# A change to a kernel

A Trainium2 kernel in Tile. Each change is traced through the code before it is run; then its result is given, and at the end why.

## The inputs

From the reference program:

~~~python
D_MODEL = 1024
BATCH = 1
SEQ = 512
DEPTH = 1
GRID_W = 64
HEAD_DIM = 64
N_Q_HEADS = 8
N_KV_HEADS = 2
Q_PER_KV = N_Q_HEADS // N_KV_HEADS
ATTN_WIDTH = N_Q_HEADS * HEAD_DIM
KV_WIDTH = N_KV_HEADS * HEAD_DIM
Q_BLOCK = 128
ROPE_THETA = 10000.0
AXIAL_DIM = HEAD_DIM // 2
SSD_D_INNER = D_MODEL
SSD_HEADDIM = 64
SSD_HEADS = SSD_D_INNER // SSD_HEADDIM
SSD_GROUPS = 2
SSD_HEADS_PER_GROUP = SSD_HEADS // SSD_GROUPS
SSD_STATE = 128
CONV_K = 5
CHUNK = 128
CONV_CH = SSD_D_INNER + 2 * SSD_GROUPS * SSD_STATE
N_BRANCH = 2
D_FF = ((8 * D_MODEL // 3 + 255) // 256) * 256
EPS = 1e-6
IN_SPLITS = (ATTN_WIDTH, KV_WIDTH, KV_WIDTH, SSD_D_INNER, CONV_CH, 2 * SSD_HEADS, N_BRANCH * D_MODEL)
D_IN_PROJ = sum(IN_SPLITS)
kernel_name = "hybrid_gqa_ssd_gated_sandwich_block"
_drawn_inputs = setup_inputs
def setup_inputs(seed: int = 0) -> dict:
    key = jax.random.key(seed)
    ks = jax.random.split(key, 24)
    L = DEPTH
    nrm = lambda k, shape, fan_in: jax.random.normal(k, shape, jnp.float32) * fan_in ** -0.5
    gain = lambda k, shape: 1.0 + 0.05 * jax.random.normal(k, shape, jnp.float32)
    dt0 = jnp.exp(jax.random.uniform(ks[6], (2, L, SSD_HEADS), jnp.float32, math.log(1e-3), math.log(1e-1)))
    dt_bias = dt0 + jnp.log(-jnp.expm1(-dt0))
    a_log = jnp.log(jax.random.uniform(ks[7], (2, L, SSD_HEADS), jnp.float32, 1.0, 16.0))
    return {
        "x": jax.random.normal(ks[0], (BATCH, SEQ, D_MODEL), jnp.float32),
        "w_in": nrm(ks[1], (L, D_MODEL, D_IN_PROJ), D_MODEL),
        "q_norm": gain(ks[2], (L, HEAD_DIM)),
        "k_norm": gain(ks[3], (L, HEAD_DIM)),
        "conv_w": nrm(ks[4], (L, CONV_K, CONV_CH), CONV_K),
        "conv_b": 0.02 * jax.random.normal(ks[5], (L, CONV_CH), jnp.float32),
        "dt_bias_f": dt_bias[0],
        "dt_bias_b": dt_bias[1],
        "a_log_f": a_log[0],
        "a_log_b": a_log[1],
        "d_skip": 1.0 + 0.1 * jax.random.normal(ks[8], (L, SSD_HEADS), jnp.float32),
        "ssd_norm": gain(ks[9], (L, SSD_D_INNER)),
        "w_attn_proj": nrm(ks[10], (L, ATTN_WIDTH, D_MODEL), ATTN_WIDTH),
        "w_ssd_proj": nrm(ks[11], (L, SSD_D_INNER, D_MODEL), SSD_D_INNER),
        "w_out": nrm(ks[12], (L, D_MODEL, D_MODEL), D_MODEL),
        "norm1_pre": gain(ks[13], (L, D_MODEL)),
        "norm1_post": gain(ks[14], (L, D_MODEL)),
        "norm2_pre": gain(ks[15], (L, D_MODEL)),
        "norm2_post": gain(ks[16], (L, D_MODEL)),
        "w_gate_up": nrm(ks[17], (L, D_MODEL, 2 * D_FF), D_MODEL),
        "w_down": nrm(ks[18], (L, D_FF, D_MODEL), D_FF),
    }
def setup_inputs(seed=0):
    import zlib
    import numpy as np
    out = dict(_drawn_inputs(seed))
    spreads = {}
    factors = {'q_norm': 8.0, 'k_norm': 8.0, 'conv_b': 2.845}
    for name, (base, spread) in spreads.items():
        noise = np.random.default_rng([zlib.crc32(name.encode()), seed]).standard_normal(out[name].shape)
        drawn = base * np.exp(spread * noise) if base else spread * noise
        out[name] = __import__('jax').numpy.asarray(drawn.astype(out[name].dtype))
    for name, factor in factors.items():
        out[name] = (out[name] * factor).astype(out[name].dtype)
    return out
~~~

## The kernel

This version passes the check below. Parts that the changes do not touch are left out, as marked.

~~~python
import numpy as np
from contextlib import ExitStack
from itertools import chain
import concourse.bass as bass
import concourse.tile as tile
from concourse import mybir
F32 = mybir.dt.float32
F32R = mybir.dt.float32r
BF16 = mybir.dt.bfloat16
I32 = mybir.dt.int32
U32 = mybir.dt.uint32
AF = mybir.ActivationFunctionType
ALU = mybir.AluOpType
AX = mybir.AxisListType
PSUM = bass.MemoryType.PSUM
DRAM = bass.MemoryType.DRAM
P = 128
D = 1024
S = 512
NT = S // P
KD = D // P
HD = 64
NQ = 8
NKV = 2
DFF = 2816
NF = DFF // P
EPS = 1e-6
NG = 2
XBH = 4
KVH = (0, 1, 3)
RBK = (5, 2)
RK = 5
XAT = (0, 0, 2, 4, 6, 8, 8, 8, 8)
WARM = 9
AHEAD = 2
C_TRIF, C_TRIB, C_ID, C_DEL, C_END = 0, 128, 256, 384, 392
R_DTB, R_AL, R_D, R_QK, R_END = 0, 32, 64, 80, 336
NPLAIN = 3
class Halves:
    def __init__(self, tiles):
        self.tiles = tiles
    def __getitem__(self, at):
        p, c = at
        i = c.start // 512
        return self.tiles[i][p, c.start - 512 * i : c.stop - 512 * i]
class Block:
    def __init__(self, ctx, tc, a, out):
        self.tc, self.nc, self.a, self.out = tc, tc.nc, a, out
        self.V, self.A, self.G, self.T = tc.nc.vector, tc.nc.scalar, tc.nc.gpsimd, tc.nc.tensor
        pool = lambda name, bufs, **kw: ctx.enter_context(tc.tile_pool(name=name, bufs=bufs, **kw))
        self.cp = pool("cp", 1)
        self.tp = pool("tp", 6)
        self.wp = pool("wp", 3)
        self.mp = pool("mp", 1)
        self.early = ExitStack()
        self.bp = self.early.enter_context(tc.tile_pool(name="bp", bufs=4))
        self.sp = self.early.enter_context(tc.tile_pool(name="sp", bufs=1))
        self.pp = pool("pp", 2, space=PSUM)
        self.dp = pool("dp", 1, space=DRAM)
        self.n = 0
        self.wseq, self.wraw, self.wready = self.weights(), [], []
    def nm(self, s):
        self.n += 1
        return f"{s}_{self.n}"
    SLOTS = {"x": 14, "z": 8, "q": 15, "t": 17, "e": 21}
    def slot(self, tag, shape, dt=F32, name="s"):
        pool = self.mp if tag == "t" else self.sp
        return pool.tile([P] + list(shape), dt, tag=tag, name=self.nm(name), bufs=self.SLOTS[tag])
    def const(self, shape, dt=F32, name="c"):
        n = self.nm(name)
        return self.cp.tile(list(shape), dt, tag=n, name=n)
    def tiny(self, n, name="t", dt=F32):
        return self.tp.tile([P, 16], dt, tag=name, name=self.nm(name))[:, :n]
    def ps(self, tag):
        return self.pp.tile([P, 512], F32, tag=tag, name=self.nm(tag))
    def load(self, dst, src):
        self.nc.sync.dma_start(dst, src)
    def weights(self):
        a = self.a
        for k0, kn in ((0, 3), (3, 3), (6, 2)):
            yield a["w_kv"][:, k0 : k0 + kn, :], kn * 288, "v" if k0 == 0 else "g"
        for j in range(12):
            yield a["w_xbc"][j], 1024, "d"
        for n in range(2):
            for i in range(4):
                yield a["w_z"][n, i], 1024, "d"
        for j in range(2 * KD):
            yield a["w_g"][j], 1024, "d"
        for j in range(KD):
            yield a["w_ap"][j], 512, "g"
        for j in range(KD):
            yield a["w_sp"][j], 1024, "g"
        for j in range(KD):
            yield a["w_o"][j], 1024, "gggggvvv"[j]
    def wload(self):
        c = next(self.wseq, None)
        if c is not None:
            src, n, lo = c
            raw = self.wp.tile([P, 1024], F32, tag="raw", name=self.nm("raw"))
            self.load(raw[:, :n], src)
            self.wraw.append((raw, n, lo, src))
    def wnext(self):
        while len(self.wready) <= AHEAD and self.presplit():
            pass
        return self.wready.pop(0)
    def presplit(self):
        if not self.wraw:
            self.wload()
        if not self.wraw:
            return False
        raw, n, lo, src = self.wraw.pop(0)
        e = self.V if lo == "v" else self.G
        h, l = (self.wp.tile([P, 1024], F32R, tag=s, name=self.nm(s), bufs=4) for s in ("whi", "wlo"))
        self.A.copy(h[:, :n], raw[:, :n])
        if lo == "d":
            self.A.mul(l[:, :n], raw[:, :n], -1.0)
            self.G.dma_start(l[:, :n], src, accum_op=ALU.add)
        else:
            e.tensor_tensor(l[:, :n], raw[:, :n], h[:, :n].bitcast(F32), ALU.subtract)
        self.wready.append((h, l))
        return True
    def square_sum(self, dst, src, scale=1.0):
        j = self.tp.tile([P, 512], BF16, tag="junk", name=self.nm("junk"), bufs=1)
        self.A.activation(j, src, AF.Square, scale=scale, accum_out=dst)
    def row_rstd(self, ss, dst, sqrt=False):
        V = self.V
        s2 = ss.rearrange("p (t i) -> p t i", i=2)
        v = self.tiny(NT, "rv")
        V.tensor_tensor(v, s2[:, :, 0], s2[:, :, 1], ALU.add)
        V.tensor_scalar(v, v, 1.0 / D, EPS, ALU.mult, ALU.add)
        V.tensor_copy(dst, self.rsqrt(v, NT, sqrt))
        diag = self.slot("t", [NT, P], name="diag")
        for t in range(NT):
            V.tensor_scalar(diag[:, t], self.ident, dst[:, t : t + 1], None, ALU.mult)
        return diag.rearrange("p t s -> p (t s)")
    def spread(self, diag, bank, tag):
        p = self.ps(bank)
        self.T.matmul(p, self.ones, diag, start=True, stop=True)
        row = self.slot(tag, [S], name="row")
        self.A.copy(row, p)
        return row
    def mm3(self, o, lh, ll, rh, rl, first, last):
        self.T.matmul(o, ll, rh, start=first, stop=False)
        self.T.matmul(o, lh, rl, start=False, stop=False)
        self.last_mm = self.T.matmul(o, lh, rh, start=False, stop=last)
    def hilo(self, hi, lo, src):
        self.last_hi = self.A.copy(hi, src)
        self.V.tensor_tensor(lo, src, hi.bitcast(F32), ALU.subtract)
    def rsqrt(self, v, n, sqrt=False):
        V = self.V
        nv, y, t = (self.tiny(n, s) for s in ("rn", "ry", "rt"))
        V.tensor_scalar(nv, v, -0.5, None, ALU.mult)
        if sqrt:
            self.last_sqrt = self.A.activation(t, v, AF.Sqrt)
            V.reciprocal(y, t)
        return self.newton(v, nv, y, t, 1 if sqrt else 3)
    def newton(self, v, nv, y, t, steps):
        V = self.V
        if steps > 1:
            yi = y.bitcast(I32)
            V.tensor_scalar(yi, v.bitcast(I32), 1, None, ALU.arith_shift_right)
            V.tensor_scalar(yi, yi, -1, 0x5F3759DF, ALU.mult, ALU.add)
        for _ in range(steps):
            if v.shape[-1] == 1:
                V.tensor_scalar(t, y, y, nv, ALU.mult, ALU.mult)
            else:
                V.tensor_tensor(t, y, y, ALU.mult)
                V.tensor_tensor(t, t, nv, ALU.mult)
            V.scalar_tensor_tensor(y, t, 1.5, y, ALU.add, ALU.mult)
        return y
    def rms_cols(self, halves, sqrt=False, scale=1.0):
        V, A = self.V, self.A
        ss = self.tiny(2, "ss")
        for i, h in enumerate(halves):
            self.square_sum(ss[:, i : i + 1], h, scale)
            if i == 0:
                V.tensor_scalar(ss[:, 0:1], ss[:, 0:1], 1.0 / D, EPS, ALU.mult, ALU.add)
        v = self.tiny(1, "rv")
        V.tensor_scalar(v, ss[:, 1:2], 1.0 / D, ss[:, 0:1], ALU.mult, ALU.add)
        return self.rsqrt(v, 1, sqrt)
    def gain(self, name, tag):
        g = []
        for i in range(2):
            t = self.slot(tag, [512], name="gn")
            self.load(t, self.a[name][i * 512 : i * 512 + 512].partition_broadcast(P))
            g.append(t)
        return g
    def setup(self):
# ... lines 189 to 192 left out
        raws = [self.wp.tile([P, 1024], F32, tag="raw", name=self.nm("raw")) for _ in range(3)]
        raws.append(Halves([self.slot("q", [512], name="raw") for _ in range(2)]))
        wh, wl = ([self.wp.tile([P, 1024], F32R, tag=n, name=self.nm(n), bufs=4) for _ in range(4)] for n in ("whi", "wlo"))
        gcol = self.const([P, KD], name="gcol")
        self.cst = cst = self.const([P, C_END], name="cst")
        self.ident = cst[:, C_ID : C_ID + P]
        half = lambda w, k: w[k // 2][:, k % 2 * 512 : k % 2 * 512 + 512]
        for k in range(KD):
            xT.append(self.slot("t", [S], name="xT"))
            self.load(xT[k], a["xT"][k * P : k * P + P])
            if k == 0:
                self.load(gcol, a["norm1_pre"])
            self.load(half(raws, k), a["w_q"][k // 2, :, k % 2 * 512 : k % 2 * 512 + 512])
            if k == 4:
                self.load(self.ident, a["cst"][:, C_ID : C_ID + P])
            for t, i in xs[XAT[k] : XAT[k + 1]]:
                self.load(x[t][i], a["x"][t * P : t * P + P, i * 512 : i * 512 + 512])
        for _ in range(3):
# ... lines 211 to 215 left out
        with self.tc.manual_schedule(engines=engines):
            V.memset(self.ones, 1.0)
            A.activation(self.tiny(1, "rt"), self.ones[:, 0:1], AF.Sqrt)
            warm = self.ps("sa")
# ... lines 220 to 222 left out
            for k in range(KD):
                xh.append(self.slot("q", [S], F32R, "xh"))
                xl.append(self.slot("x", [S], F32R, "xl"))
                A.mul(xh[k], xT[k], gcol[:, k : k + 1])
                A.copy(half(wh, k), half(raws, k))
                V.scalar_tensor_tensor(xl[k], xT[k], gcol[:, k : k + 1], xh[k].bitcast(F32), ALU.mult, ALU.subtract)
                last = (V if k < 1 else G).tensor_tensor(half(wl, k), half(raws, k), half(wh, k).bitcast(F32), ALU.subtract)
                for t, i in xs[XAT[k] : XAT[k + 1]]:
                    self.square_sum(ss[:, 2 * t + i : 2 * t + i + 1], x[t][i])
                if k == RK:
                    diag = self.row_rstd(ss, self.rstd, sqrt=True)
            rb = self.ps("sa")
            for k in range(KD):
                for t in range(NT):
                    tok = slice(t * P, t * P + P)
                    self.mm3(pq[t], xh[k][:, tok], xl[k][:, tok], half(wh, k), half(wl, k), k == 0, k == KD - 1)
                    if (k, t) == RBK:
                        T.matmul(rb, self.ones, diag, start=True, stop=True)
        self.hT = [[self.bp.tile([P, 4, S], F32R, tag="b8", name=self.nm("hT")) for _ in range(2)] for _ in range(2)]
# ... lines 242 to 244 left out
        for k in range(KD):
# ... lines 246 to 248 left out
            with self.tc.issue_after(first.ins):
                for _ in range(KVH.count(k)):
                    self.presplit()
            if k == XBH:
                self.early_hi = self.last_hi
# ... lines 254 to 272 left out
    def hk(self, T2, k, sl=slice(0, S)):
        return T2[0][k // 4][:, k % 4, sl], T2[1][k // 4][:, k % 4, sl]
    def rope_tables(self):
        V = self.V
        tab = self.slot("t", [2, NT, HD], name="tab")
        self.load(tab, self.a["rope"])
        cos, sin = tab[:, 0], tab[:, 1]
        gq = self.rows[:, R_QK : R_QK + 256].rearrange("p (i d) -> p i d", i=4)
        self.rc = self.slot("t", [2, NT, HD], name="rc")
        self.rs = self.slot("t", [2, NT, HD], name="rs")
        for j, sc in ((0, HD ** -0.5), (1, 1.0)):
            for dst, tab, gi in ((self.rc, cos, 2 * j), (self.rs, sin, 2 * j + 1)):
                V.scalar_tensor_tensor(dst[:, j], tab, sc, gq[:, gi].unsqueeze(1).to_broadcast([P, NT, HD]), ALU.mult, ALU.mult)
        self.qT = []
        self.kT = [[self.slot("q", [S], F32R, "kT") for _ in range(2)] for _ in range(NKV)]
    def head_squares(self, src, i):
        sq = self.slot("t", [512], name="sq")
        self.A.activation(sq, src, AF.Square)
        self.V.tensor_reduce(self.hr[0][:, 8 * i : 8 * i + 8], self.hv(sq), AX.X, ALU.add)
    def head_rstd(self):
        ss, nv, y, t = self.hr
        self.V.tensor_scalar(ss, ss, 1.0 / HD, EPS, ALU.mult, ALU.add)
        self.V.tensor_scalar(nv, ss, -0.5, None, ALU.mult)
        self.newton(ss, nv, y, t, 3)
        self.hr = y
    def head_rope(self, src, cos, sin, nh):
        n = nh * HD
        h3 = lambda z: z.rearrange("p (h d) -> p h d", h=nh)
        v5 = lambda z: z.rearrange("p (h e b d) -> p h e b d", h=nh, e=2, b=2)
        b1, b2 = self.slot("t", [n], name="b1"), self.slot("t", [n], name="b2")
        for b in range(2):
            self.G.tensor_tensor(v5(b2)[:, :, :, b], v5(src)[:, :, :, 1 - b], sin(b), ALU.mult)
        self.V.tensor_tensor(h3(b1), h3(src), cos, ALU.mult)
        return b1, b2
    def head_norm(self, b1, b2, nh, r):
        h = b1.rearrange("p (h d) -> p h d", h=nh)
        self.V.tensor_tensor(b1, b1, b2, ALU.add)
        self.V.tensor_tensor(h, h, r.unsqueeze(2).to_broadcast([P, nh, HD]), ALU.mult)
        return h
    def trr(self, dst, src):
        self.T.transpose(dst.bitcast(F32R), src, self.identr)
    def qrope(self, q, t):
        tab = self.rs[:, 0, t].rearrange("p (e b d) -> p e b d", e=2, b=2)
        bb = self.head_rope(q, self.rc[:, 0, t].unsqueeze(1).to_broadcast([P, NQ, HD]),
                            lambda b: tab[:, :, b].unsqueeze(1).to_broadcast([P, NQ, 2, 16]), NQ)
        yield
        r = self.head_norm(*bb, NQ, self.hr[:, 8 * t : 8 * t + 8])
        for i in range(2):
            st = self.slot("t", [4, 2, HD], F32R, "stq")
            self.hilo(st[:, :, 0], st[:, :, 1], r[:, 4 * i : 4 * i + 4])
            self.stq[t].append(st)
        yield
    def q_transposed(self, h):
        p = self.ps("sb")
        for t in range(NT):
            self.trr(p[:, t * P : t * P + P], self.stq[t][h // 4][:, h % 4].rearrange("p e d -> p (e d)"))
        qT = self.slot("q", [S], F32R, "qT")
        (self.A.copy if h % 2 else self.V.tensor_copy)(qT, p)
        self.qT.append(qT)
    def kvproj(self):
        V, A, T, a = self.V, self.A, self.T, self.a
        w = []
        for k0, kn in ((0, 3), (3, 3), (6, 2)):
            with self.tc.issue_after(self.early_hi.ins):
                h, l = self.wnext()
            for k in range(kn):
                w.append((h[:, k * 288 : k * 288 + 288], l[:, k * 288 : k * 288 + 288]))
        self.vt = self.const([P, NT, NKV * HD], name="vt")
        self.dtr = self.const([P, NT, 32], name="dtr")
        kk = self.slot("t", [NT, NKV * HD], name="k")
        pks = [self.ps(tag) for tag in ("sb", "sb", "sa", "sa")]
        for k in range(KD):
            for t, pk in enumerate(pks):
                hh, hl = self.hk(self.hT, k, slice(t * P, t * P + P))
                self.mm3(pk[:, :288], hh, hl, *w[k], k == 0, k == KD - 1)
        for t, pk in enumerate(pks):
            A.copy(kk[:, t], pk[:, :128])
            A.copy(self.vt[:, t], pk[:, 128:256])
            V.tensor_tensor(self.dtr[:, t], pk[:, 256:288], self.rows[:, R_DTB : R_DTB + 32], ALU.add)
        return kk
    def krope(self, kk):
        V, A = self.V, self.A
# ... lines 355 to 357 left out
        s5 = sin.rearrange("p t g (e b d) -> p (t g) e b d", e=2, b=2)
        bb = self.head_rope(kk.rearrange("p t d -> p (t d)"), cos.rearrange("p t g d -> p (t g) d"),
                            lambda b: s5[:, :, :, b], NT * NKV)
        yield
        r = self.head_norm(*bb, NT * NKV, self.hr[:, 32:40])
        for half in range(2):
            st = [self.slot("t", [4, 2, HD], F32R, "stk") for _ in range(2)]
            src = r[:, 4 * half : 4 * half + 4].unsqueeze(2).to_broadcast([P, 4, 2, HD])
            A.copy(st[0], src)
            V.tensor_tensor(st[1], src, st[0].bitcast(F32), ALU.subtract)
            self.stk.append(st)
        yield
    def k_transposed(self, half):
        V, A = self.V, self.A
        for e in range(2):
            p = self.ps("sb")
            for i in range(4):
                self.trr(p[:, i * P : i * P + P], self.stk[half][e][:, i].rearrange("p e d -> p (e d)"))
            p4 = p.rearrange("p (t g s) -> p t g s", t=2, g=2)
            for g in range(NKV):
                dst = self.kT[g][e][:, half * 256 : half * 256 + 256].rearrange("p (t s) -> p t s", t=2)
                (A.copy if g else V.tensor_copy)(dst, p4[:, :, g])
    def decays(self):
        V, A, T = self.V, self.A, self.T
        new = lambda name: self.const([P, NT, 32], name=name)
        packs = []
        def tmp(name):
            i = len(packs) % 4
            if i == 0:
                packs.append(self.slot("t", [4, NT, 32], name="dk"))
            else:
                packs.append(packs[-1])
            return packs[-1][:, i]
        x = self.dtr
        ax, u, w, d, m, ln = (tmp(n) for n in ("ax", "u", "w", "d", "m", "ln"))
        V.tensor_single_scalar(ax, x, -1.0, ALU.mult)
        V.tensor_tensor(ax, ax, x, ALU.max)
        A.activation(u, ax, AF.Exp, scale=-1.0)
        V.tensor_single_scalar(w, u, 1.0, ALU.add)
        A.activation(ln, w, AF.Ln)
        V.tensor_single_scalar(d, w, 1.0, ALU.subtract)
        V.tensor_single_scalar(m, d, 0.0, ALU.is_equal)
        V.tensor_tensor(d, d, m, ALU.add)
        V.reciprocal(d, d)
        V.tensor_tensor(ln, ln, u, ALU.mult)
        V.tensor_tensor(ln, ln, d, ALU.mult)
        V.tensor_tensor(m, m, u, ALU.mult)
        V.tensor_tensor(ln, ln, m, ALU.add)
        self.dt = dt = new("dt")
        V.scalar_tensor_tensor(dt, x, 0.0, ln, ALU.max, ALU.add)
        ea = self.rows[:, R_AL : R_AL + 32]
        with self.tc.issue_after(self.last_silu.ins):
            A.activation(ea, ea, AF.Exp)
        v = tmp("v")
        V.tensor_single_scalar(v, dt, 1e-37, ALU.max)
        A.activation(v, v, AF.Ln)
        adt = tmp("adt")
        V.scalar_tensor_tensor(adt, dt, -1.0, ea.unsqueeze(1).to_broadcast([P, NT, 32]), ALU.mult, ALU.mult)
        af, ab = (z.rearrange("p (c h) -> p c h", c=NT) for z in (tmp("ab").rearrange("p c h -> p (c h)")[:, i : i + 64] for i in (0, 64)))
        V.tensor_copy(af, adt[:, :, 0:16])
        V.tensor_copy(ab, adt[:, :, 16:32])
        f2 = lambda z: z.rearrange("p c h -> p (c h)")
        yield
        p = self.ps("sc")
        T.matmul(p[:, 0:64], self.cst[:, C_TRIF : C_TRIF + P], f2(af), start=True, stop=True)
        T.matmul(p[:, 64:128], self.cst[:, C_TRIB : C_TRIB + P], f2(ab), start=True, stop=True)
        T.matmul(p[:, 128:256], self.ones, f2(adt), start=True, stop=True)
        fg, tot = tmp("fg"), tmp("tot")
        V.tensor_copy(fg[:, :, 0:16], p[:, 0:64].rearrange("p (c h) -> p c h", c=NT))
        V.tensor_copy(fg[:, :, 16:32], p[:, 64:128].rearrange("p (c h) -> p c h", c=NT))
        V.tensor_copy(f2(tot), p[:, 128:256])
        self.ecs, self.dec, self.wst = new("ecs"), new("dec"), new("wst")
        A.activation(self.ecs, fg, AF.Exp)
        A.activation(self.dec, tot, AF.Exp)
        V.tensor_tensor(tot, tot, fg, ALU.subtract)
        A.activation(self.wst, tot, AF.Exp)
        V.tensor_tensor(self.wst, self.wst, dt, ALU.mult)
        V.tensor_tensor(v, v, fg, ALU.subtract)
        stl = self.slot("t", [NT, 32, 4], F32R, "stl")
        str_ = self.slot("t", [NT, 32, 4], F32R, "str")
        one = self.ones.rearrange("p (a b) -> p a b", a=NT)
        for st, src, j, o in ((stl, v, 2, 0), (str_, fg, 0, 2)):
            V.tensor_copy(st[:, :, :, j], src)
            V.tensor_tensor(st[:, :, :, j + 1], src, st[:, :, :, j].bitcast(F32), ALU.subtract)
            V.tensor_copy(st[:, :, :, o], one)
            V.tensor_copy(st[:, :, :, o + 1], one)
        self.lT = self.const([P, NT, P], F32R, "lT")
        self.rT = self.const([P, NT, P], F32R, "rT")
        yield
        for st, dst in ((stl, self.lT), (str_, self.rT)):
            p = self.ps("sc")
            for c in range(NT):
                T.transpose(p[:, c * P : c * P + P].bitcast(F32R), st[:, c].rearrange("p r j -> p (r j)"), self.identr)
            A.copy(dst, p.rearrange("p (c s) -> p c s", c=NT))
        yield
    def xbc(self, qs, kk):
        V, A, T, a = self.V, self.A, self.T, self.a
        self.xs = [[self.slot("x", [512], name="xs") for _ in range(2)] for _ in range(NT)]
        self.Bt, self.BT, self.CT = [], [], []
        self.stk, self.stq = [], [[] for _ in range(NT)]
        def heads():
            self.head_squares(kk.rearrange("p t d -> p (t d)"), NT)
            self.head_rstd()
        k, q = self.krope(kk), [self.qrope(qs[t], t) for t in range(NT)]
        go = lambda g: lambda: next(g)
        tasks = {0: [heads], 1: [go(k)], 2: [go(k), go(q[0])], 3: [go(q[0]), go(q[1])], 4: [go(q[1]), go(q[2])],
                 5: [go(q[2]), go(q[3])], 6: [go(q[3])]}
        xt = lambda half, c: lambda: self.x_transposed(half, u, c)
        kt = lambda half: lambda: self.k_transposed(half)
        bt = lambda g: lambda: self.b_transposed(u[8 + g])
        qt = lambda h: lambda: self.q_transposed(h)
        inner = {4: ([kt(0)], [kt(1)]), 5: ([xt(0, 0), xt(0, 1)], [xt(0, 2), xt(0, 3)]), 7: ([], [qt(0)]), 8: ([qt(1)], [qt(2)]),
                 9: ([xt(1, 0), xt(1, 1)], [xt(1, 2), xt(1, 3)]), 10: ([bt(0), qt(3)], [qt(4), qt(5)]), 11: ([bt(1), qt(6)], [qt(7)])}
        u = []
        def silu():
            self.last_silu = A.activation(u[-1], u[-1], AF.Silu)
            if len(u) > 8:
                (self.BT if len(u) < 11 else self.CT).append(u[-1])
        engines = {getattr(mybir.EngineType, n) for n in ("PE", "Activation", "DVE", "Pool")}
        with self.tc.manual_schedule(engines=engines):
            for j in range(12):
                wh, wl = self.wnext()
                p = self.ps(("mm", "sc")[j // 2 % 2])
                first, second = inner.get(j, ([], []))
                self.chan_major(p, wh, wl, self.hT, ks=range(4), last=False)
                for f in first:
                    f()
                self.chan_major(p, wh, wl, self.hT, ks=range(4, KD), first=False)
                for f in second:
                    f()
                un = self.slot("z" if j < 8 else "x", [S], name="u")
                A.activation(un, p, AF.Identity, bias=self.cw[:, j, 5:6], scale=self.cw[:, j, 2:3])
                if u:
                    silu()
                u.append(un)
                for k, lo_o, n, lo_i in ((0, 2, S - 2, 0), (1, 1, S - 1, 0), (3, 0, S - 1, 1), (4, 0, S - 2, 2)):
                    V.scalar_tensor_tensor(un[:, lo_o : lo_o + n], p[:, lo_i : lo_i + n], self.cw[:, j, k : k + 1],
                                           un[:, lo_o : lo_o + n], ALU.mult, ALU.add)
                for f in tasks.get(j, ()):
                    f()
            silu()
    def x_transposed(self, half, u, c):
        p = self.ps("sa")
        for i in range(4):
            self.T.transpose(p[:, i * P : i * P + P], u[4 * half + i][:, c * P : c * P + P], self.ident)
        self.A.copy(self.xs[c][half], p)
    def b_transposed(self, u):
        p = self.ps("sa")
        for c in range(NT):
            self.T.transpose(p[:, c * P : c * P + P], u[:, c * P : c * P + P], self.ident)
        b = self.slot("x", [NT, P], name="Bt")
        self.A.copy(b, p.rearrange("p (c n) -> p c n", c=NT))
        self.Bt.append(b)
    def chan_major(self, p, wh, wl, hT, sl=slice(0, S), ks=range(KD), first=True, last=True):
        ks = list(ks)
        for k in ks:
            hh, hl = self.hk(hT, k, sl)
            c = slice(k * P, k * P + P)
            self.mm3(p[:, sl], wh[:, c], wl[:, c], hh, hl, first and k == ks[0], last and k == ks[-1])
    def zproj(self):
        self.z = [[None, None] for _ in range(NT)]
        for n in range(2):
            w = [self.wnext() for _ in range(4)]
            for t in range(NT):
                p = self.ps("mm")
                for k in range(KD):
                    hh, hl = self.hk(self.hT, k, slice(t * P, t * P + P))
                    wh, wl = w[k // 2]
                    c = slice((k % 2) * 512, (k % 2) * 512 + 512)
                    self.mm3(p, hh, hl, wh[:, c], wl[:, c], k == 0, k == KD - 1)
                z = self.slot("z", [512], name="z")
                self.A.copy(z, p)
                self.z[t][n] = z
                yield 5.2
    def softmax_rows(self, h):
        V, A, T = self.V, self.A, self.T
        g = h // (NQ // NKV)
        prs = []
        for t in range(NT):
            ps = self.ps("sa")
            q = self.qT[h][:, t * P : t * P + P]
            T.matmul(ps, q, self.kT[g][1], start=True, stop=False)
            self.last_score = T.matmul(ps, q, self.kT[g][0], start=False, stop=True)
            nmax = self.tiny(1, "nmax")
            V.tensor_reduce(nmax, ps, AX.X, ALU.max, negate=True)
            pr = self.slot("t", [512], name="pr")
            sm = self.tiny(1, "sm")
            self.last_exp = A.activation(pr, ps, AF.Exp, bias=nmax, accum_out=sm)
            rc = self.tiny(1, "rc")
            V.reciprocal(rc, sm)
            V.tensor_scalar(pr, pr, rc, None, ALU.mult)
            prs.append(pr)
        return prs
    def transpose_probs(self, prs):
        pt = []
        for k in range(NT):
            pp = self.ps("sb")
            for t in range(NT):
                self.T.transpose(pp[:, t * P : t * P + P], prs[t][:, k * P : k * P + P], self.ident)
            d = self.slot("t", [S], name="pt")
            (self.A.copy if k % 2 else self.V.tensor_copy)(d, pp)
            pt.append(d)
        return pt
    def attention(self, decays):
        self.aT = []
        prs, pts = {0: self.softmax_rows(0)}, {}
        for h in range(NQ):
            if h + 1 < NQ:
                prs[h + 1] = self.softmax_rows(h + 1)
            if h in (1, 3):
                with self.tc.issue_after(self.last_score.ins):
                    next(decays)
            yield 1.7
            pts[h] = self.transpose_probs(prs.pop(h))
            yield 1.8
            if h % 2:
                po = self.ps("sc")
                for k in range(NT):
                    for i in range(2):
                        g = (h - 1 + i) // (NQ // NKV)
                        self.T.matmul(po[i * HD : i * HD + HD, :], self.vt[:, k, g * HD : g * HD + HD], pts[h - 1 + i][k],
                                      start=k == 0, stop=k == NT - 1)
                hi, lo = self.slot("q", [S], F32R, "aTh"), self.slot("q", [S], F32R, "aTl")
                self.hilo(hi, lo, po)
                self.aT.append((hi, lo))
                yield 3.7
    def attn_proj(self):
        self.at = []
        for j in range(KD):
            wh, wl = self.wnext()
            p = self.ps("mm")
            for k in range(4):
                c = slice(k * P, k * P + P)
                self.mm3(p, wh[:, c], wl[:, c], *self.aT[k], k == 0, k == 3)
            at = self.slot("t", [S], name="at")
            self.A.copy(at, p)
            self.at.append(at)
    def spill(self, p):
        st = self.tp.tile([P, S], F32, tag="spill", name=self.nm("spill"), bufs=2)
        self.A.copy(st, p)
        n = self.nm("spd")
        d = self.dp.tile([P, S], F32, tag=n, name=n)
        self.load(d, st)
        return d
    def gates(self, js):
        for j in js:
            wh, wl = self.wnext()
            p = self.ps("mm")
            self.chan_major(p, wh, wl, self.hT)
            self.g_d[j] = self.spill(p)
            yield 5.2
    @staticmethod
    def hv(t):
        return t.rearrange("p (h d) -> p h d", h=8)
    def bch(self, t, c, d, g):
        return t[:, c, d * 16 + g * 8 : d * 16 + g * 8 + 8].unsqueeze(2).to_broadcast([P, 8, HD])
    def step(self, H, c, d, g):
        xw = self.slot("t", [512], name="xw")
        self.V.tensor_tensor(self.hv(xw), self.hv(self.xs[c][g]), self.bch(self.wst, c, d, g), ALU.mult)
        p = self.ps("sb")
        self.T.matmul(p, self.Bt[g][:, c], xw, start=True, stop=True)
        n = self.slot("t", [512], name="H")
        if H is None:
            self.A.copy(n, p)
        else:
            self.G.tensor_tensor(self.hv(n), self.hv(H), self.bch(self.dec, c, d, g), ALU.mult)
            self.V.tensor_tensor(n, n, p, ALU.add)
        return n
    def ssd_pre(self, c, g):
        V, A, T = self.V, self.A, self.T
        cc = slice(c * P, c * P + P)
        pcb = self.ps("sb")
# ... lines 630 to 639 left out
    def ssd_decay(self, c, g, b, cb):
        V, A, T = self.V, self.A, self.T
# ... lines 642 to 647 left out
        pf, pb = self.ps("sa"), self.ps("sa")
# ... lines 649 to 651 left out
        E = self.slot("t", [4, P], name="E")
# ... lines 653 to 657 left out
    def ssd_combine(self, c, g, yd, dcol, H):
        V, G, T = self.V, self.G, self.T
# ... lines 660 to 664 left out
            po = self.ps("sb")
# ... lines 666 to 672 left out
    def ssd(self):
        V, T = self.V, self.T
# ... lines 675 to 677 left out
        for c in range(NT - 1, 0, -1):
            for g in range(2):
                hb[c - 1][g] = self.step(hb[c][g], c, 1, g)
                yield 0.9
        hf = [None, None]
        units = [(c, g, b) for c in range(NT) for g in range(2) for b in range(2)]
        pre, E = {}, {}
        def ahead(i):
            if i < len(units):
                c, g, b = units[i]
                if b == 0:
                    pre[c, g] = self.ssd_pre(c, g)
                E[i] = self.ssd_decay(c, g, b, pre[c, g][0])
        ahead(0)
        for i, (c, g, b) in enumerate(units):
            ahead(i + 1)
            if b == 0:
                yd = self.ps("sc")
            for j in range(4):
                h = 4 * b + j
                T.matmul(yd[:, h * HD : h * HD + HD], E[i][:, j], self.xs[c][g][:, h * HD : h * HD + HD], start=True, stop=True)
            yield 1.6
            if b == 1:
                self.ssd_combine(c, g, yd, pre[c, g][1], (hf[g], hb[c][g]))
                yield 1.7
                if c < NT - 1:
                    hf[g] = self.step(hf[g], c, 0, g)
                    yield 0.9
                if g == 1:
                    for i2 in range(2):
                        self.square_sum(self.zss[:, 2 * c + i2 : 2 * c + i2 + 1], self.z[c][i2])
    def ssd_transposed(self):
        self.yT = [[self.bp.tile([P, 4, S], F32R, tag="b8", name=self.nm("yT")) for _ in range(2)] for _ in range(2)]
        for k in range(KD):
            p = self.ps(("sa", "sb")[k // 2 % 2])
            for c in range(NT):
                self.T.transpose(p[:, c * P : c * P + P], self.z[c][k // 4][:, (k % 4) * P : (k % 4) * P + P], self.ident)
            hi, lo = self.hk(self.yT, k)
            g = self.gssd[:, k : k + 1]
            self.A.mul(hi, p, g)
            self.V.scalar_tensor_tensor(lo, p, g, hi.bitcast(F32), ALU.mult, ALU.subtract)
    def y_rstd(self):
        diag = self.row_rstd(self.zss, self.rstd)
        self.ry = self.spread(diag, "sb", "t")
    def mix(self):
        V, A, G = self.V, self.A, self.G
        self.mT = []
        for j in range(KD):
            wh, wl = self.wnext()
            p = self.ps(("mm", "sc")[j % 2])
            self.chan_major(p, wh, wl, self.yT)
# ... lines 729 to 744 left out
    def banks8(self):
        return [[self.ps(tag) for _ in range(2)] for tag in ("sa", "sb", "mm", "sc")]
    def token_major8(self, nk, ntail, lhs, epilogue):
        po = self.banks8()
        w = []
        def one(k, t, n):
            hh, hl = lhs(k)
            wh, wl = w[k]
            tok, c = slice(t * P, t * P + P), slice(n * 512, n * 512 + 512)
            self.mm3(po[t][n], hh[:, tok], hl[:, tok], wh[:, c], wl[:, c], k == 0, k == nk - 1)
        for k in range(nk):
            w.append(self.wnext())
            if k < nk - ntail:
                for t in range(NT):
# ... lines 759 to 769 left out
    def out_proj(self):
        V, A, G, T = self.V, self.A, self.G, self.T
        self.h2T = [[self.sp.tile([P, 4, S], F32R, tag="h", name=self.nm("h2T"), bufs=4) for _ in range(2)] for _ in range(2)]
        half = lambda i, t: [x[i][:, :, t * 256 : t * 256 + 256] for x in self.h2T]
        self.blk = {"A11": half(0, 0), "A12": half(1, 0), "A22": half(1, 1)}
        for n in ("R1", "R2", "R3", "R4"):
            self.blk[n] = [self.sp.tile([P, 4, 256], F32R, tag="R", name=self.nm(n), bufs=8) for _ in range(2)]
# ... lines 777 to 781 left out
            ps = [self.ps(("sa", "sb", "mm", "sc")[t]) for _ in range(2)]
# ... lines 783 to 807 left out
        def epilogue(t, po):
# ... lines 809 to 818 left out
            d = self.dp.tile([P, D], F32, tag=n, name=n)
# ... lines 820 to 830 left out
    def product(self, dst, w, a, start):
        ah, al = self.blk[a]
        for k in range(4):
            c = slice(k * P, k * P + P)
            for i, (x, y) in enumerate(((w[1][:, c], ah), (w[0][:, c], al), (w[0][:, c], ah))):
                self.T.matmul(dst, x, y[:, k], start=start and k == 0 and i == 0, stop=k == 3 and i == 2, skip_group_check=True)
    def ffn(self, blocks2, blocks3, combine):
        V, A, G = self.V, self.A, self.G
        self.act = []
        def raws(j):
            raw = [self.wp.tile([P, 1024], F32, tag="raw", name=self.nm("raw")) for _ in range(2)]
            for i in range(2):
                self.load(raw[i], self.a["w_gu"][j, :, 2 * i : 2 * i + 2, :])
            return raw
        def prepare_plain(j):
            w = {}
            raw = raws(j)
            for n, (i, c) in {"B11": (0, 0), "B12": (0, 1), "B21": (1, 1), "B22": (1, 0)}.items():
                w[n] = hi, lo = [self.slot("t", [512], F32R, s) for s in ("ph", "pl")]
                A.copy(hi, raw[i][:, c * 512 : c * 512 + 512])
                V.tensor_tensor(lo, raw[i][:, c * 512 : c * 512 + 512], hi.bitcast(F32), ALU.subtract)
            return w
        def plainly(p, w, u, sl):
            for i in range(2):
                wh, wl = w[f"B{i + 1}{u + 1}"]
                for k in range(4):
                    c = slice(k * P, k * P + P)
                    self.mm3(p[:, sl], wh[:, c], wl[:, c], self.h2T[0][i][:, k, sl], self.h2T[1][i][:, k, sl],
                             i == 0 and k == 0, i == 1 and k == 3)
        def prepare(j):
            wgu = self.a["w_gu"][j]
            raw = self.wp.tile([P, 1024], F32, tag="raw", name=self.nm("raw"))
            b11 = self.slot("e", [512], name="b11")
            p13 = self.wp.tile([P, 1024], F32, tag="raw", name=self.nm("raw"))
# ... lines 865 to 870 left out
            def split(src, dst, lo):
                A.copy(dst[0], src)
                lo.tensor_tensor(dst[1], src, dst[0].bitcast(F32), ALU.subtract)
            w["B11"] = [self.slot("e", [512], F32R, "b11") for _ in range(2)]
            wide = [[self.wp.tile([P, 1024], F32R, tag=s, name=self.nm(s), bufs=4) for s in ("whi", "wlo")] for _ in range(3)]
# ... lines 876 to 887 left out
        def activate(j, up, sign, g):
            V.tensor_tensor(g, g, rb, ALU.mult)
            A.activation(g, g, AF.Silu)
            act = self.slot("t" if j < self.SLOTS["t"] else "e", [S], name="act")
            V.scalar_tensor_tensor(act, up, sign, g, ALU.mult, ALU.mult)
            self.act.append(act)
        def finish(j, w, u, x7, pw, g):
            self.product(u[:, :256], w["P1"], "R1", False)
            up = self.slot("e", [512], name="up")
            A.copy(up[:, :256], pw[:, :256])
            V.tensor_tensor(up[:, :256], up[:, :256], u[:, :256], ALU.add)
            V.tensor_tensor(up[:, 256:], x7, u[:, :256], ALU.add)
            activate(j, up, -1.0, g)
# ... lines 901 to 903 left out
            ps = [self.ps("sa" if j == 0 else "sb") for _ in range(2)]
# ... lines 905 to 923 left out
                ps = [self.ps("sa") for _ in range(2)]
# ... lines 925 to 928 left out
            A.activation(g, g, AF.Silu)
            act = self.slot("t", [S], name="act")
            V.tensor_tensor(act, g, ps[1], ALU.mult)
            self.act.append(act)
        for j in range(NPLAIN, NF):
            with self.tc.issue_after(last_hi.ins):
                w = prepare(j)
            v, u = self.ps("sb"), self.ps("sa")
            self.product(v[:, :256], w["B21"], "A12", True)
            self.product(u[:, :256], w["B11"], "A11", True)
            if late:
                finish(*late)
            g = self.slot("e", [512], name="g")
            A.copy(g[:, :256], v[:, :256])
            V.tensor_tensor(g[:, :256], g[:, :256], u[:, :256], ALU.add)
            px, pw = self.ps("sc"), self.ps("mm")
            self.product(px[:, :256], w["P3"], "R3", True)
            x7 = self.slot("e", [256], name="x7")
            A.copy(x7, px[:, :256])
            self.product(pw[:, :256], w["B22"], "R4", True)
            self.product(u[:, :256], w["P2"], "R2", False)
            self.product(px[:, :256], w["P4"], "A22", False)
            A.copy(g[:, 256:], px[:, :256])
            V.tensor_tensor(g[:, 256:], g[:, 256:], u[:, :256], ALU.add)
            late = (j, w, u, x7, pw, g)
        finish(*late)
    def down(self):
        V, A = self.V, self.A
        g = self.gain("norm2_post", "e")
        self.wseq = ((self.a["w_dn"][j], 1024, "v") for j in range(NF))
        split = {}
        def lhs(k):
            for i in range(k // 2 * 2, min(k // 2 * 2 + 4, NF), 2):
                if i not in split:
                    split[i] = hi, lo = [self.sp.tile([P, 2, S], F32R, tag="R", name=self.nm(n), bufs=8) for n in ("ach", "acl")]
                    for e in range(2):
                        A.copy(hi[:, e], self.act[i + e])
                        V.tensor_tensor(lo[:, e], self.act[i + e], hi[:, e].bitcast(F32), ALU.subtract)
            return [h[:, k % 2] for h in split[k // 2 * 2]]
        def epilogue(t, po):
            x = [self.slot("e", [512], name="x2") for _ in range(2)]
            for i in range(2):
                self.load(x[i], self.x2_d[t][:, i * 512 : i * 512 + 512])
            m = [self.slot("e", [512], name="o") for _ in range(2)]
            r2 = self.rstd[:, t : t + 1]
            r = self.rms_cols(po, sqrt=True, scale=r2)
            V.tensor_tensor(r, r, r2, ALU.mult)
            for i in range(2):
                V.tensor_tensor(m[i], po[i], g[i], ALU.mult)
            for i in range(2):
                V.scalar_tensor_tensor(m[i], m[i], r, x[i], ALU.mult, ALU.add)
                self.load(self.out[t * P : t * P + P, i * 512 : i * 512 + 512], m[i])
        self.token_major8(NF, 4, lhs, epilogue)
    @staticmethod
    def weave(main, main_us, fill, fill_us):
        done = at = 0.0
        for us in main:
            at += us
            while done / fill_us < at / main_us:
                n = next(fill, None)
                if n is None:
                    break
                done += n
        for _ in fill:
            pass
    def run(self):
        qs = self.setup()
        self.rope_tables()
        self.xbc(qs, self.kvproj())
        self.g_d = [None] * (2 * KD)
        fill = chain(self.zproj(), self.gates(range(NG)))
        decays = self.decays()
        next(decays)
        self.weave(self.attention(decays), 46.0, fill, 5.2 * (8 + NG))
        with self.tc.issue_after(self.last_exp.ins):
            for z in self.z:
                for i in range(2):
                    self.A.activation(z[i], z[i], AF.Silu)
        self.weave(self.ssd(), 41.0, self.gates(range(NG, 2 * KD)), 5.2 * (2 * KD - NG))
        self.ssd_transposed()
        self.attn_proj()
        self.mix()
        self.early.close()
        with self.tc.tile_pool(name="lp", bufs=1, reuse_waits="tile") as self.sp:
            self.feed_forward()
    def feed_forward(self):
        with self.tc.manual_schedule(engines={mybir.EngineType.PE}):
            self.ffn(*self.out_proj())
        self.down()
def shape_constants():
    i = np.arange(P)
    c = np.zeros((P, C_END), np.float32)
    c[:, C_TRIF : C_TRIF + P] = i[:, None] <= i[None, :]
    c[:, C_TRIB : C_TRIB + P] = i[:, None] >= i[None, :]
    c[:, C_ID : C_ID + P] = i[:, None] == i[None, :]
    c[:, C_DEL : C_DEL + 8] = ((i[:, None] % 64) // 4) % 8 == np.arange(8)[None, :]
    return c
def rope_tables():
    f = np.float32
    half = HD // 2
    inv = f(10000.0) ** (-np.arange(0, half, 2, dtype=f) / f(half))
    tok = np.arange(S)
    ang = [(tok // 64).astype(f)[:, None] * inv[None], (tok % 64).astype(f)[:, None] * inv[None]]
    cos = np.concatenate([np.cos(ang[0])] * 2 + [np.cos(ang[1])] * 2, 1)
    sin = np.concatenate([-np.sin(ang[0]), np.sin(ang[0]), -np.sin(ang[1]), np.sin(ang[1])], 1)
    lay = lambda tab: tab.reshape(NT, P, HD).transpose(1, 0, 2)
    return np.stack([lay(cos), lay(sin)], 1).astype(f)
def lay_out(inputs):
    g = {n: np.asarray(v)[0] for n, v in inputs.items()}
    w = g["w_in"]
    q, kv, z, xbc, dt, gt = (w[:, s] for s in (slice(0, 512), slice(512, 768), slice(768, 1792), slice(1792, 3328),
                                               slice(3328, 3360), slice(3360, 5408)))
    def rows(m, n, kk):
        K, N = m.shape
        return m.reshape(K // (P * kk), kk, P, N // n, n).transpose(3, 0, 2, 1, 4).reshape(N // n, K // (P * kk), P, kk * n)
    def pairs(m):
        gt, up = m[:NF], m[NF:]
        return np.stack([gt[..., :512], up[..., :512], up[..., 512:], gt[..., 512:]], 2)
    swap = np.arange(HD).reshape(2, 2, 16)[:, ::-1].reshape(HD)
    r = [g["dt_bias_f"], g["dt_bias_b"], g["a_log_f"], g["a_log_b"], g["d_skip"],
         g["q_norm"], g["q_norm"][swap], g["k_norm"], g["k_norm"][swap]]
    conv = np.concatenate([g["conv_w"], g["conv_b"][None]], 0)
    o = {
        "x": g["x"],
        "cst": shape_constants(),
        "rope": rope_tables(),
        "rows": np.concatenate(r),
        "conv": conv.reshape(6, 12, P).transpose(2, 1, 0),
        "w_q": rows(q, 512, 2)[0],
        "w_kv": np.concatenate([kv, dt], 1).reshape(KD, P, 288).transpose(1, 0, 2),
        "w_xbc": rows(xbc, P, KD)[:, 0],
        "w_z": rows(z, 512, 2),
        "w_g": rows(gt, P, KD)[:, 0],
        "w_ap": rows(g["w_attn_proj"], P, 4)[:, 0],
        "w_sp": rows(g["w_ssd_proj"], P, KD)[:, 0],
        "w_o": g["w_out"].reshape(KD, P, D),
        "w_gu": pairs(rows(g["w_gate_up"], P, KD)[:, 0]),
        "w_dn": g["w_down"].reshape(NF, P, D),
    }
    o["xT"] = g["x"].T
    for n in ("norm1_pre", "ssd_norm"):
        o[n] = g[n].reshape(KD, P).T
# ... lines 1071 to 1073 left out
def kernel(**inputs):
# ... lines 1075 to 1078 left out
    for n, v in lay_out(inputs).items():
        arrays[f"in_{n}"] = v
        a[n] = nc.dram_tensor(f"in_{n}", v.shape, mybir.dt.from_np(v.dtype), kind="ExternalInput").ap()
    out = nc.dram_tensor("out_0", (S, D), F32, kind="ExternalOutput").ap()
# ... lines 1083 to 1087 left out
~~~

## The check

Each version is built for the chip and then run in the instruction-level simulator with its race detector on. The run must end, and the outputs must be finite and agree with the reference within bounds. A version can fail by a data race, a semaphore race, a deadlock, NaN or inf, wrong values, a read of memory that it has not written, or a refusal by the build. The simulator fills memory that was never written with NaN and refuses most reads of bytes that still belong to an earlier tile. Tile gives a tile its slot at its first write; tiles of one tag take their slots in the order in which the code first writes them, while other ready work may be reordered; a deadlock over slots is found when the kernel is built. The race detector takes semaphore waits and drains, with what follows from them, as order. Queue order serves between TensorE's matmuls and transposes, except in the row-tile case below; on another engine it does not order a compute instruction's write after an earlier compute instruction's read, whatever the distance. It also counts as data races, when nothing orders them, two engines on one PSUM bank and 32-partition quadrant, reads included; two matmuls from different row tiles of one tiling mode into one bank and quadrant; and two Pool instructions in which different Q7 cores both read or both write the same 16 partitions, the cores being counted from each operand's start partition. A wait on an engine's compute instruction covers its earlier compute instructions. Most reads of SBUF or PSUM bytes last written under another tensor's name are refused, padding included.

## Change 1, to the kernel above

~~~diff
--- before.py
+++ after.py
@@ -99,8 +99,8 @@
             raw = self.wp.tile([P, 1024], F32, tag="raw", name=self.nm("raw"))
             self.load(raw[:, :n], src)
             self.wraw.append((raw, n, lo, src))
-    def wnext(self):
-        while len(self.wready) <= AHEAD and self.presplit():
+    def wnext(self, ahead=AHEAD):
+        while len(self.wready) <= ahead and self.presplit():
             pass
         return self.wready.pop(0)
     def presplit(self):
@@ -450,7 +450,7 @@
                 T.transpose(p[:, c * P : c * P + P].bitcast(F32R), st[:, c].rearrange("p r j -> p (r j)"), self.identr)
             A.copy(dst, p.rearrange("p (c s) -> p c s", c=NT))
         yield
-    def xbc(self, qs, kk):
+    def xbc(self, qs, kk, z):
         V, A, T, a = self.V, self.A, self.T, self.a
         self.xs = [[self.slot("x", [512], name="xs") for _ in range(2)] for _ in range(NT)]
         self.Bt, self.BT, self.CT = [], [], []
@@ -466,8 +466,9 @@
         kt = lambda half: lambda: self.k_transposed(half)
         bt = lambda g: lambda: self.b_transposed(u[8 + g])
         qt = lambda h: lambda: self.q_transposed(h)
-        inner = {4: ([kt(0)], [kt(1)]), 5: ([xt(0, 0), xt(0, 1)], [xt(0, 2), xt(0, 3)]), 7: ([], [qt(0)]), 8: ([qt(1)], [qt(2)]),
-                 9: ([xt(1, 0), xt(1, 1)], [xt(1, 2), xt(1, 3)]), 10: ([bt(0), qt(3)], [qt(4), qt(5)]), 11: ([bt(1), qt(6)], [qt(7)])}
+        inner = {5: ([], [kt(0)]), 6: ([kt(1)], [xt(0, 0), xt(0, 1)]), 7: ([xt(0, 2), xt(0, 3)], []), 9: ([qt(0)], [qt(1)]),
+                 10: ([xt(1, 0), xt(1, 1)], [xt(1, 2), xt(1, 3)]), 11: ([qt(2), qt(3)], [bt(0)]),
+                 12: ([qt(4), qt(5)], [bt(1)]), 13: ([qt(6), qt(7)], [])}
         u = []
         def silu():
             self.last_silu = A.activation(u[-1], u[-1], AF.Silu)
@@ -496,6 +497,11 @@
                 for f in tasks.get(j, ()):
                     f()
             silu()
+            for j in (12, 13):
+                for half in inner[j]:
+                    next(z)
+                    for f in half:
+                        f()
     def x_transposed(self, half, u, c):
         p = self.ps("sa")
         for i in range(4):
@@ -517,7 +523,7 @@
     def zproj(self):
         self.z = [[None, None] for _ in range(NT)]
         for n in range(2):
-            w = [self.wnext() for _ in range(4)]
+            w = [self.wnext(3 - i) for i in range(4)]
             for t in range(NT):
                 p = self.ps("mm")
                 for k in range(KD):
@@ -525,10 +531,12 @@
                     wh, wl = w[k // 2]
                     c = slice((k % 2) * 512, (k % 2) * 512 + 512)
                     self.mm3(p, hh, hl, wh[:, c], wl[:, c], k == 0, k == KD - 1)
+                    if k == 3:
+                        yield 2.6
                 z = self.slot("z", [512], name="z")
                 self.A.copy(z, p)
                 self.z[t][n] = z
-                yield 5.2
+                yield 2.6
     def softmax_rows(self, h):
         V, A, T = self.V, self.A, self.T
         g = h // (NQ // NKV)
@@ -994,12 +1002,13 @@
     def run(self):
         qs = self.setup()
         self.rope_tables()
-        self.xbc(qs, self.kvproj())
+        z = self.zproj()
+        self.xbc(qs, self.kvproj(), z)
         self.g_d = [None] * (2 * KD)
-        fill = chain(self.zproj(), self.gates(range(NG)))
+        fill = chain(z, self.gates(range(NG)))
         decays = self.decays()
         next(decays)
-        self.weave(self.attention(decays), 46.0, fill, 5.2 * (8 + NG))
+        self.weave(self.attention(decays), 46.0, fill, 5.2 * (6 + NG))
         with self.tc.issue_after(self.last_exp.ins):
             for z in self.z:
                 for i in range(2):
~~~

### Trace

1. Hunks in order.
 - `wnext(self, ahead=AHEAD)`: the look-ahead becomes an argument; tags `raw` (3), `whi`/`wlo` (4 each).
 - `xbc(self, qs, kk, z)`: takes a generator.
 - `inner`: the k, x, q and B transposes move to later trips; PSUM tags `sa`, `sb`; SBUF tags `t`, `q`, `x`, `z`.
 - After the last `silu()`: four `next(z)` calls inside the manual schedule, with transposes between them; tag `mm`, SBUF tag `z`.
 - `zproj`: `wnext(3 - i)`, and a second yield after k = 3.
 - `run`: `z` is created early, chained into `fill`, and the weave total becomes 6 + NG.

2. Weight count. `KVH` = (0, 1, 3) gives three presplits in setup, so `wready` holds 3 when `kvproj` begins. Its three `wnext()` calls: 3 pops to 2; then 2→3→2 twice. Each trip of `xbc` does the same, so after j = 11 there are 2 ready: z0 and z1. On the first `next(z)`, i = 0: `len <= 3` splits z2 and z3, giving 4, and pops to 3. For i = 1 the bound is 2 and the length 3, so it pops to 2; i = 2 pops to 1; i = 3 pops to 0. Exactly four are held and nothing is split beyond them.

3. Do these splits block an ordered engine for ever? With four slots, z2 takes the slot of x10 and z3 that of x11. Their releases are the matmuls of trips 10 and 11, written earlier on PE. ACT reaches `A.copy(h...)` for z3 after the last `silu()`, which needs the DVE taps of trip 11, which need only that trip's PSUM and Identity. Nothing there waits for a z matmul. Had the old look-ahead of 2 stayed, a fifth z split would stand on ACT before `self.A.copy(z, p)` and wait for w[0], which is read up to t = 3; `3 - i` prevents that.

4. The low half: `A.mul(l, raw, -1.0)`, then `self.G.dma_start(l..., accum_op=ALU.add)`. Accumulation issued from GpSimd is the legal path, as the Trainium skill's DMA page states, with a caution about another access to the same bytes. Here the earlier write is `A.mul` and the later reader is `mm3`, both on the tracked tile `l`, so Tile waits on the completion. The `raw` loads are on sync, outside the four manual engines, and need only an earlier `A.mul` to free one of 3 slots.

5. PSUM `mm`. Trips 8 and 9 use `("mm", "sc")[j // 2 % 2]` = mm; trips 10 and 11 use sc. The two z tiles at t = 0 and 1 take the banks of trips 8 and 9, whose readers (Identity and four DVE taps) are already written. Is a half-finished group safe across a yield? The PSUM page says a `first_mm` clears bits only in its own bank and quadrants. Between halves, `q_transposed` writes sb; `b_transposed`, between the two z tiles, writes sa. In the weave, attention uses sa, sb and sc, decays sc; gates use mm but follow zproj in the chain. The group keeps its bits, and k still runs 0..7 with start at 0 and stop at 7.

6. Moved k transposes. `kt(0)` reads `stk[0]` at j = 5 and `kt(1)` reads `stk[1]` at j = 6. `tasks` fills both in the second `go(k)` at j = 2. Each takes two sb banks; `kt(1)` waits for the copies of `kt(0)`, written on ACT and DVE in trip 5 ahead of that trip's taps. Both halves of kT are filled before attention reads them.

7. Moved x and B transposes. `xt(0, ·)` at j = 6 and 7 reads u[0..3]; u[3] gets Silu at j = 4. `xt(1, ·)` at j = 10 reads u[4..7]; u[7] gets Silu at j = 8. `bt(0)` at j = 11 reads u[8], Silu at j = 9; `bt(1)` after the loop reads u[9], Silu at j = 10. All four xs of each half are covered, and both Bt are appended in order 0, 1.

8. Moved q transposes. The last `go(q[3])` is at j = 6, and `qt(0)` is now at j = 9. Order: 0, 1 at j = 9; 2, 3 at 11; 4, 5 and 6, 7 after the loop. `self.qT.append` therefore keeps index h. Two sb banks rotate, each freed by a copy written before the next pair.

9. Does the longer life of stk and stq lock tag `t` (17)? At the tasks of j = 5, counted from the printed lines: rc and rs 2, stk 4, stq 6, b1/b2 of q2 and q3 4, that is 16. Setup's tag for qs is left out; if it were `t`, one qs more gives 17, and the stk pair of `kt(0)` is freed by PE work earlier in trip 5, which depends on no later DVE work. At j = 6, `kt(1)` precedes the last stq writes: stq 8, b1/b2 2, rc/rs 2, well inside. Unseen krope lines may take more temporaries, but every release is by work written earlier in queue order. After j = 6 no printed `xbc` line claims a `t` slot until decays, by which time all stq readers are written.

10. Tags `z`, `x`, `q`. u[0..7] fill all eight z slots. The z copies at t = 0 and 1 need two of them; u[0..3] were last read at j = 7 and u[4..7] at j = 10, earlier on PE. For `x`: xs 8 + u 4 + Bt 2 = 14, exactly its slots, with xl released by the setup matmuls. For `q`: kT 4 + qT 8 = 12 of 15. No allocation size or tag changes.

11. Ordered queues at the tail. PE: z k 0..3, qt4, qt5, z k 4..7, bt1, then the same with qt6 and qt7. ACT: splits z2 and z3, copy qT5, copy z, copy Bt1, copy qT7, copy z. DVE: qT4, qT6. Pool: two accumulating DMAs. Each wait points to an earlier entry of the listing, so the queues form no cycle. bt1's bank and those of qt4 and qt5 were freed in trips 10 and 11, those of qt6 and qt7 by the copies qT4 and qT5.

12. Rest of zproj and `run`. Four nexts finish t = 0 and 1 of n = 0, and `self.z` is set on the first one. Six tiles remain, matching 6 + NG. At n = 1, four new splits take the slots of z0..z3, whose last matmuls are already written. Gates then begin with `wready` empty and split three. `for z in self.z` rebinds the name only after `chain` holds the generator and the weave has drained it, so every tile exists before Silu. The `weights()` order xbc, z, g still matches the consumers.

13. Weighing. The riskiest new access is the z3 split on in-order ACT ahead of the first z matmul; `wnext(3 - i)` with the slot of x11, freed by earlier PE work, closes it. Next is the mm group held open across transposes, closed by the separate tags. Arithmetic and k order are unchanged. The left-out setup and krope lines leave a small doubt on tag `t`. The forecast is a pass.

Verdict before the run: it passes the check (chance of passing: 88 in 100).

### Result

The version passed the check.

## Why change 1 passed

A near version deadlocked:

~~~text
DeadlockException: Deadlock detected!
Tile whi_248_1258 (needed by I-1260, InstTensorCopy from kernel.py::114) is waiting for a slot of tag 'whi' of pool 'wp' (bufs=4); all of that tag's slots are held by whi_222_1120, whi_231_1183, whi_242_1244, whi_245_1251.
Tile raw_385_1718 (needed by I-1719, InstDMACopy from kernel.py::77) is waiting for a slot of tag 'raw' of pool 'wp' (bufs=3); all of that tag's slots are held by raw_247_1256, raw_250_1263, raw_382_1711.
Tile sb_264_1338 (needed by I-1339, InstMatmult from kernel.py::313) is waiting for a slot of tag 'sb' of pool 'pp' (bufs=2); all of that tag's slots are held by sb_256_1290, sb_262_1331.
[cut]
~~~

From that version to this one:

~~~diff
--- before.py
+++ after.py
@@ -100,6 +100,6 @@
             self.load(raw[:, :n], src)
             self.wraw.append((raw, n, lo, src))
-    def wnext(self):
-        while len(self.wready) <= AHEAD and self.presplit():
+    def wnext(self, ahead=AHEAD):
+        while len(self.wready) <= ahead and self.presplit():
             pass
         return self.wready.pop(0)
@@ -524,5 +524,5 @@
         self.z = [[None, None] for _ in range(NT)]
         for n in range(2):
-            w = [self.wnext() for _ in range(4)]
+            w = [self.wnext(3 - i) for i in range(4)]
             for t in range(NT):
                 p = self.ps("mm")
~~~

The riskiest spot is the first `next(z)`, which now runs inside `manual_schedule` with Activation as an ordered queue. `w = [self.wnext(3 - i) for i in range(4)]` keeps it right. Two weights are ready, so the first call splits z2 and z3. The other three calls split nothing, and exactly four `whi` slots are in use.

The near version used plain `wnext()`, which keeps topping up to three ready weights. It splits z4 and z5 as well before any z matmul. Its message shows this: `whi_248_1258` is refused while `whi_222_1120`, `whi_231_1183`, `whi_242_1244` and `whi_245_1251` hold all four slots. By the numbering these are z4 and z0 to z3.

z0 is read until the t = 3 matmuls, written after `xbc` ends. The z4 `A.copy` stands on ACT ahead of the qT5 copy, so an `sb` bank is likely never freed, as the wait of `sb_264_1338` suggests. `self.A.copy(z, p)` of t = 0 stands on ACT behind the z4 split too, so t = 0 and t = 1 keep both `mm` banks and PE cannot reach t = 3.

The deciding rule comes from the message and the code: a tile waits for a slot of its tag, and an ordered queue cannot pass that wait. In the kernel before the change plain `wnext()` was harmless because `zproj` ran outside that schedule, where other ready ACT work could go first. The deadlock is a build failure, so no program reaches a chip.

The trace in hindsight. Step 3 decided it: it named the fifth z split, its wait for w[0] up to t = 3, and `3 - i` as the line that prevents it. The near version's message confirms that account. Recounted and agreeing: two ready weights after j = 11, pops to 3, 2, 1, 0, `x` at 14 of 14, `q` at 12 of 15, six z tiles left. Step 2 rests on setup lines partly left out for the starting state. Step 9 rests on unseen setup and krope lines for tag `t`; the pass settles that no slot deadlock arises there, though its exact peak stays uncounted.

To carry over. When a weight-consuming generator is moved into a manually scheduled region, count how many tiles its look-ahead claims before the matmuls that free the first one, and compare that with the tag's slots.
